# A change to a kernel

A Trainium2 kernel in raw Bass. Each change is traced through the code before it is run; then its result is given, and at the end why.

## The inputs

From the reference program:

~~~python
D_MODEL = 1024
BATCH = 1
SEQ = 1024
DEPTH = 1
MLA_HEADS = 8
QK_NOPE = 64
QK_ROPE = 32
V_HEAD = 64
Q_LORA = 256
KV_LORA = 128
ROPE_THETA = 10000.0
Q_BLOCK = 128
MLA_WIDTH = MLA_HEADS * V_HEAD
RWKV_HEADS = 8
RWKV_HEAD = 64
RWKV_WIDTH = RWKV_HEADS * RWKV_HEAD
DECAY_LORA = 64
A_LORA = 64
GATE_LORA = 128
GN_EPS = 64e-5
N_BRANCHES = 2
MIX_WIDTH = MLA_WIDTH + RWKV_WIDTH
FFN_HIDDEN = 2816
CONV_WIDTH = 3
NORM_EPS = 1e-6
MLA_COLS = Q_LORA + KV_LORA + QK_ROPE
RWKV_COLS = 3 * RWKV_WIDTH + A_LORA + 2 * DECAY_LORA + 2 * GATE_LORA
GATE_COLS = N_BRANCHES * D_MODEL
IN_COLS = MLA_COLS + RWKV_COLS + GATE_COLS
N_MIXERS = 4
D_FF = 4 * D_MODEL
RMS_EPS = 1e-6
CONV_KERNEL = 31
SHORT_CONV = 3
FOX_HEADS = 16
FOX_HEAD_DIM = D_MODEL // FOX_HEADS
GLA_HEADS = 4
GLA_DK = D_MODEL // 2
GLA_DV = D_MODEL
GLA_DK_HEAD = GLA_DK // GLA_HEADS
GLA_DV_HEAD = GLA_DV // GLA_HEADS
GLA_GATE_RANK = 16
GLA_TAU = 16.0
GLA_CHUNK = 64
_drawn_inputs = setup_inputs
def setup_inputs(seed=0):
    out = dict(first_inputs(seed))
    for name, value in second_inputs(seed + 1).items():
        if name != "x":
            out[name + "_2"] = value
    return out
def setup_inputs(seed=0):
    import zlib
    import numpy as np
    out = dict(_drawn_inputs(seed))
    spreads = {}
    factors = {'b_gate': 3.178,
     'q_a_norm_g': 8.0,
     'kv_a_norm_g': 8.0,
     'qn_norm_g': 8.0,
     'qr_norm_g': 8.0,
     'kn_norm_g': 8.0,
     'kr_norm_g': 8.0,
     'w2': 64.0,
     'a0': 14.144,
     'ln_x_b': 30.069,
     'ffn_conv_b': 19.98,
     'a_b_in_2': 67.212,
     'a_conv_b_2': 59.531,
     'a_ln_b_2': 86.914,
     'a_b_out_2': 60.801,
     'a2': 3.703,
     'k_k': 24.317,
     'k_a': 8.0,
     'r_k': 4.833,
     'ln_x_g': 8.0,
     'norm_ffn_g': 5.502,
     'mix_norm_2': 26.4,
     'mlp_norm_2': 3.738,
     'a_ln_g_2': 32.294}
    for name, (base, spread) in spreads.items():
        noise = np.random.default_rng([zlib.crc32(name.encode()), seed]).standard_normal(out[name].shape)
        drawn = base * np.exp(spread * noise) if base else spread * noise
        out[name] = __import__('jax').numpy.asarray(drawn.astype(out[name].dtype))
    for name, factor in factors.items():
        out[name] = (out[name] * factor).astype(out[name].dtype)
    return out
~~~

## The kernel

This version passes the check below. Parts that the changes do not touch are left out, as marked.

~~~python
import math
import numpy as np
import concourse.bass as bass
from concourse import mybir
F32 = mybir.dt.float32
F32R = mybir.dt.float32r
I32 = mybir.dt.int32
OP = mybir.AluOpType
AF = mybir.ActivationFunctionType
AX = mybir.AxisListType.X
S = 1024
KB = 1024
KAPPA = math.exp(-0.5)
VC = {}
def _vcols():
    at = 0
    for name, n in (("norm_mix_g", 8), ("b_gate", 16), ("mu_p", 16), ("mu_n", 16), ("qn_g", 1), ("kn_g", 1),
                    ("q_a_g", 2), ("kv_a_g", 1), ("norm_ffn_g", 8), ("conv_w", 66), ("conv_b", 22),
                    ("mix_norm", 8), ("mlp_norm", 8), ("a_b_in", 16), ("a_conv_w", 248), ("a_conv_b", 8),
                    ("a_ln_g", 8), ("a_ln_b", 8), ("a_b_out", 8)):
        VC[name] = at
        at += n
    return at
NV = _vcols()
ROWS = ["a0", "w0f", "w0b", "k_k", "k_a", "r_k", "ln_g", "ln_b"]
CC = {}
def _ccols():
    at = 0
    for name, n in (("ident", 128), ("ones", 128), ("id64", 64), ("ones2", 2), ("tri", 4 * 128), ("smask", 2 * 256),
                    ("lmask", 4 * 64), ("bm", 64), ("id16", 16), ("bd", 128), ("invf", 16), ("mhalf", 24), ("qscale", 1)):
        CC[name] = at
        at += n
    return at
NC_ = _ccols()
def constants():
# ... lines 36 to 40 left out
    c[:, CC["id64"]:CC["id64"] + 64] = np.tile(np.eye(64), (2, 1))
# ... lines 42 to 67 left out
PANELS = (["mla0", "mla1"] + [f"rw{i}" for i in range(8)] + [f"gt{i}" for i in range(8)] + ["uq", "ukv"]
# ... lines 69 to 72 left out
PIX = {n: i for i, n in enumerate(PANELS)}
CUT = 700
NPE = 5
TILES = (0, 7, 1, 6, 2, 5, 3, 4)
ATT = 0.50
class Engine:
    def __init__(self, sem):
        self.sem, self.n, self.ops, self.seen = sem, 0, [], {}
    def wait(self, *toks):
        for t in toks:
            if t is None:
                continue
            if isinstance(t, list):
                self.wait(*t)
                continue
            sem, val = t
            if self.seen.get(sem.name, 0) < val:
                self.seen[sem.name] = val
                self.ops.append(lambda e, sem=sem, val=val: e.wait_ge(sem, val))
    def do(self, fn, sig=True):
        if not sig:
            self.ops.append(fn)
            return None
        self.n += 1
        self.ops.append(lambda e: fn(e).then_inc(self.sem, 1))
        return (self.sem, self.n)
    def tt(self, out, a, b, op, sig=True):
        return self.do(lambda e: e.tensor_tensor(out, a, b, op), sig)
    def ts(self, out, a, s1, s2, op0, op1=None, sig=True):
        if op1 is None:
            return self.do(lambda e: e.tensor_scalar(out, a, s1, None, op0), sig)
        return self.do(lambda e: e.tensor_scalar(out, a, s1, s2, op0, op1), sig)
    def stt(self, out, a, s, b, op0, op1, sig=True):
        return self.do(lambda e: e.scalar_tensor_tensor(out=out, in0=a, scalar=s, in1=b, op0=op0, op1=op1), sig)
    def copy(self, out, a, sig=True):
        return self.do(lambda e: e.tensor_copy(out, a), sig)
    def red(self, out, a, op, sig=True, negate=False):
        return self.do(lambda e: e.tensor_reduce(out, a, AX, op, negate=negate), sig)
    def recip(self, out, a, sig=True):
        return self.do(lambda e: e.reciprocal(out, a), sig)
    def memset(self, out, v, sig=True):
        return self.do(lambda e: e.memset(out, v), sig)
    def act(self, out, a, f, scale=1.0, bias=0.0, accum=None, sig=True):
        if accum is None:
            return self.do(lambda e: e.activation(out, a, f, bias=bias, scale=scale), sig)
        return self.do(lambda e: e.activation(out, a, f, bias=bias, scale=scale, accum_out=accum), sig)
    def mm(self, out, lhsT, rhs, start, stop, sig=False, free=False):
        return self.do(lambda e: e.matmul(out, lhsT, rhs, start=start, stop=stop, skip_group_check=free), sig)
    def tr(self, out, a, ident, sig=False):
        return self.do(lambda e: e.transpose(out, a, ident), sig)
class Dma:
    def __init__(self, eng, sems):
        self.eng, self.sems, self.k, self.last = eng, sems, 0, {}
    def go(self, out, in_):
        i = self.k % len(self.sems)
        n = self.k // len(self.sems) + 1
        self.k += 1
        sem = self.sems[i]
        if n > 1:
            self.eng.wait((sem, 16 * (n - 1)))
        self.eng.ops.append(lambda e: e.dma_start(out, in_).then_inc(sem, 16))
        self.last[i] = (sem, 16 * n)
        return (sem, 16 * n)
class Banks:
    def __init__(self, aps):
        self.aps, self.free, self.k = aps, [[] for _ in aps], 0
    def take(self, pe):
        i = self.k % len(self.aps)
        self.k += 1
        pe.wait(*self.free[i])
        return i, self.aps[i]
    def done(self, i, *toks):
        self.free[i] = list(toks)
def build(nc, A, out, dbg=None):
    base = -(-nc.sbuf_base // 64) * 64
    def sb(name, kb, shape, dt=F32):
        return nc.alloc_sbuf_tensor_at(name, shape, dt, offset=base + int(kb * 1024))
    T = Engine(nc.alloc_semaphore("s_pe"))
    V = Engine(nc.alloc_semaphore("s_dve"))
    C = Engine(nc.alloc_semaphore("s_act"))
    G = Engine(nc.alloc_semaphore("s_pool"))
    P = Engine(nc.alloc_semaphore("s_sp"))
    ld = Dma(P, [nc.alloc_semaphore(f"s_ld{i}") for i in range(16)])
    st = Dma(G, [nc.alloc_semaphore(f"s_st{i}") for i in range(8)])
    ps = nc.alloc_psum_tensor("ps", [128, 4096], F32)
    bank = [ps[:, 512 * i:512 * (i + 1)] for i in range(8)]
    cc = sb("cc", 195, [128, NC_])
    vc = sb("vc", 195 + 9, [128, NV])
    t_cc = ld.go(cc[:, :], A["consts"])
    t_vc = ld.go(vc[:, :], A["vecs"])
    def K(name, n, o=0):
        return cc[:, CC[name] + o:CC[name] + o + n]
    def vec(name, i=0, p0=0, p1=128):
        return vc[p0:p1, VC[name] + i:VC[name] + i + 1]
    ident, ones = K("ident", 128), K("ones", 128)
    raw = [sb(f"raw{i}", 8 * i, [128, 2048]) for i in range(3)]
    whi = [sb(f"whi{i}", 24 + 16 * i, [128, 2048], F32R) for i in range(2)]
    wlo = [sb(f"wlo{i}", 32 + 16 * i, [128, 2048], F32R) for i in range(2)]
    NP = len(PANELS)
    p_ld, p_sp, p_pe = [None] * NP, [None] * NP, [None] * NP
    state = {"ld": 0, "sp": 0, "end": PIX["wo0"]}
    def load_panels(upto):
        while state["ld"] < min(upto, state["end"]):
            i = state["ld"]
            if i >= 3:
                P.wait(p_sp[i - 3])
            p_ld[i] = ld.go(raw[i % 3][:, :], A["panels"][i])
            state["ld"] += 1
    def split_panels(upto, after=()):
        while state["sp"] < min(upto, state["end"]):
            i = state["sp"]
            load_panels(i + 1)
            C.wait(p_ld[i], p_pe[i - 2] if i >= 2 else None, *after)
            hi = C.act(whi[i % 2][:, :], raw[i % 3][:, :], AF.Copy)
            V.wait(p_ld[i], hi)
            lo = V.tt(wlo[i % 2][:, :], raw[i % 3][:, :], whi[i % 2][:, :].bitcast(F32), OP.subtract)
            p_sp[i] = [hi, lo]
            state["sp"] += 1
            load_panels(i + 3)
    def panel(i):
        split_panels(i + 1)
        T.wait(p_sp[i])
        return whi[i % 2], wlo[i % 2]
    def panel_done(i, tok):
        p_pe[i] = tok
        split_panels(i + 3)
    Hhi = sb("Hhi", 56, [128, 8, S], F32R)
    Hlo = sb("Hlo", 88, [128, 8, S], F32R)
    xT = sb("xT", 120, [128, 8, S])
    ring = Banks(bank)
    def hs(h):
        return slice(512 * h, 512 * (h + 1))
    def cm(w, wcols, mov, kcs, sig=True):
        n0, n1 = wcols
        M = n1 - n0
        b = [ring.take(T) for _ in range(2)]
        for x, kc in enumerate(kcs):
            wk = kc if not isinstance(kc, tuple) else kc[0]
            mk = kc if not isinstance(kc, tuple) else kc[1]
            for q, (wi, mi) in enumerate(((0, 0), (0, 1), (1, 0))):
                for h in range(2):
                    last = x == len(kcs) - 1 and q == 2
                    tok = T.mm(b[h][1][0:M, :], w[wi][:, wk, n0:n1], mov[mi][:, mk, 512 * h:512 * (h + 1)],
                               start=(x == 0 and q == 0), stop=last, sig=last)
                    if last:
                        b[h] = (b[h][0], b[h][1], tok)
        return b
    def split(src, hi, lo, toks_in, toks_free, eng):
        C.wait(toks_in, toks_free)
        a = C.act(hi, src, AF.Copy)
        eng.wait(toks_in, toks_free, a)
        b = eng.tt(lo, src, hi.bitcast(F32), OP.subtract)
        return [a, b]
    def cms(outs, mov, t_mov):
        bs = [[ring.take(T) for _ in range(2)] for _ in outs]
        for kc in range(8):
            T.wait(t_mov[kc])
            for x, (w, (n0, n1)) in enumerate(outs):
                for q, (wi, mi) in enumerate(((0, 0), (0, 1), (1, 0))):
                    for h in range(2):
                        last = kc == 7 and q == 2
                        tok = T.mm(bs[x][h][1][0:n1 - n0, :], w[wi][:, kc, n0:n1],
                                   mov[mi][:, kc, 512 * h:512 * (h + 1)], start=kc == 0 and q == 0, stop=last, sig=last)
                        if last:
                            bs[x][h] = (bs[x][h][0], bs[x][h][1], tok)
        return bs
    def rms(gname, tmp, rs, t_x, t_h, t_rs=None):
        b = [ring.take(T) for _ in range(2)]
        out_t, t_mm = [], [None, None]
        for kc in range(8):
            t = tmp[kc % 2]
            C.wait(t_x[kc], t_mm[kc % 2], t_vc)
            a = C.act(t, xT[:, kc, :], AF.Square)
            T.wait(a, t_cc)
            for h in range(2):
                t_mm[kc % 2] = T.mm(b[h][1], ones, t[:, 512 * h:512 * (h + 1)], kc == 0, kc == 7, sig=h == 1)
            C.wait(t_h)
            a = C.act(Hhi[:, kc, :], xT[:, kc, :], AF.Copy, scale=vec(gname, kc))
            V.wait(t_x[kc], t_vc, t_h, a)
            v = V.stt(Hlo[:, kc, :], xT[:, kc, :], vec(gname, kc), Hhi[:, kc, :].bitcast(F32), OP.mult, OP.subtract)
            out_t.append([a, v])
        V.wait(t_mm[1], t_rs)
        for h in range(2):
            v = V.ts(rs[:, 512 * h:512 * (h + 1)], b[h][1], 1.0 / KB, 1e-6, OP.mult, OP.add)
            ring.done(b[h][0], v)
        C.wait(v)
        a = C.act(rs, rs, AF.Sqrt)
        V.wait(a)
        return out_t, V.recip(rs, rs)
    scr = {}
    def dram(name, shape):
        scr[name] = nc.dram_tensor(name, shape, F32, kind="Internal").ap()
        return scr[name]
    stores = []
    t_x = [ld.go(xT[:, kc, :], A["xT"][:, kc, :]) for kc in range(8)]
    load_panels(3)
    tmp = [sb(f"tmp{i}", 152 + 4 * i, [128, S])[:, :] for i in range(2)]
    rs = sb("rs", 160, [128, S])[:, :]
    mlac = sb("mlac", 164, [128, 8, 416])
    ub = [sb(f"ub{i}", 177.5 + 4.25 * i, [128, S + 2]) for i in range(2)]
    so = [sb(f"so{i}", 186.25 + 4 * i, [128, S]) for i in range(2)]
    c0 = sb("c0", 194.5, [128, 16])
    V.wait(t_vc)
    v = V.tt(c0[:, :], vc[:, VC["mu_p"]:VC["mu_p"] + 16], vc[:, VC["mu_n"]:VC["mu_n"] + 16], OP.add)
    V.wait(v)
    t_c0 = V.ts(c0[:, :], c0[:, :], -1.0, 1.0, OP.mult, OP.add)
    t_pad = []
    for i in range(2):
        V.memset(ub[i][:, 0:1], 0.0)
        t_pad.append(V.memset(ub[i][:, S + 1:S + 2], 0.0))
    t_H, t_rs = rms("norm_mix_g", tmp, rs, t_x, [])
    rst = sb("rst", 194.625, [128, 8])
    V.wait(t_rs, t_H)
    v = V.tt(tmp[0].rearrange("p (j t) -> p j t", j=8), rs.rearrange("p (j t) -> p j t", j=8),
             ident[:, None, :].broadcast_to([128, 8, 128]), OP.mult)
    V.wait(v)
    t_rst = V.red(rst[:, :], tmp[0].rearrange("p (j t) -> p j t", j=8), OP.add)
    t_mlac = [[None, None] for _ in range(8)]
    for i in range(2):
        whi_, wlo_ = panel(PIX[f"mla{i}"])
        W = [x[:, 0:8 * 208].rearrange("p (k n) -> p k n", k=8) for x in (whi_, wlo_)]
        bs, toks = [None] * 8, [None] * 8
        for js in (range(6), range(6, 8)):
            for j in js:
                bs[j] = ring.take(T)
            for kc in range(8):
                T.wait(t_H[kc])
                for j in js:
                    for q, (mi, wi) in enumerate(((0, 0), (0, 1), (1, 0))):
                        tok = T.mm(bs[j][1][:, 0:208], (Hhi, Hlo)[mi][:, kc, 128 * j:128 * (j + 1)], W[wi][:, kc, :],
                                   kc == 0 and q == 0, kc == 7 and q == 2, sig=kc == 7 and q == 2)
                    toks[j] = tok
        for j in range(8):
            C.wait(toks[j], t_rst)
            a = C.act(mlac[:, j, 208 * i:208 * (i + 1)], bs[j][1][:, 0:208], AF.Copy, scale=rst[:, j:j + 1])
            t_mlac[j][i] = a
            ring.done(bs[j][0], a)
        panel_done(PIX[f"mla{i}"], tok)
    rwt = dram("rwt", [16, 128, S])
    RW = [(i // 2, 128 * (i % 2), 128) for i in range(12)] + [(6, 0, 128), (6, 128, 64), (7, 0, 128), (7, 128, 128)]
    t_so = [None, None]
    t_ub = [None, None]
    t_rw = []
    for ch in range(16):
        pi, n0, M = RW[ch]
        i = PIX[f"rw{pi}"]
        whi_, wlo_ = panel(i)
        nn = 192 if pi == 6 else 256
        W = [x[:, 0:8 * nn].rearrange("p (k n) -> p k n", k=8) for x in (whi_, wlo_)]
        b = cm(W, (n0, n0 + M), (Hhi, Hlo), range(8))
        if n0 == 128:
            panel_done(i, b[1][2])
        u, o = ub[ch % 2], so[ch % 2]
        V.wait(t_ub[ch % 2], t_pad[ch % 2], t_rs, b[0][2])
        a = V.tt(u[0:M, 1:513], b[0][1][0:M, :], rs[0:M, 0:512], OP.mult)
        ring.done(b[0][0], a)
        V.wait(b[1][2])
        a = V.tt(u[0:M, 513:1025], b[1][1][0:M, :], rs[0:M, 512:1024], OP.mult)
        ring.done(b[1][0], a)
        V.wait(a, t_so[ch % 2], t_c0, t_pad[ch % 2])
        v = V.ts(o[0:M, :], u[0:M, 1:S + 1], c0[0:M, ch:ch + 1], None, OP.mult)
        V.wait(v)
        v = V.stt(o[0:M, :], u[0:M, 0:S], vec("mu_p", ch, 0, M), o[0:M, :], OP.mult, OP.add)
# ... lines 336 to 355 left out
    qgs = sb("qgs", 157, [128, 1])
    P.wait(t_H, t_rst)
    t_pos = ld.go(pos[:, :], A["pos"])
    t_rg = ld.go(rg[:, :, :], A["rgain"][None, :, :].broadcast_to([128, 2, 32]))
    cs = sb("cs", 152, [128, 2, 8, 16])
    ang = sb("ang", 153, [128, 128])[:, :]
    kk_ = sb("kk_", 153.5, [128, 128])[:, :]
    rr = sb("rr", 154, [128, 128])[:, :]
    posf = sb("posf", 154.5, [128, 8])[:, :]
    V.wait(t_pos, t_H, t_rst, v)
    v = V.copy(posf, pos[:, :])
    V.wait(v, t_cc)
    v = V.tt(ang.rearrange("p (j f) -> p j f", j=8), posf[:, :, None].broadcast_to([128, 8, 16]),
             K("invf", 16)[:, None, :].broadcast_to([128, 8, 16]), OP.mult)
    MAGIC = 12582912.0
    V.wait(v)
    v = V.ts(kk_, ang, 1.0 / (2 * math.pi), MAGIC, OP.mult, OP.add)
    V.wait(v)
    v = V.ts(kk_, kk_, -MAGIC, None, OP.add)
    c1 = 6.28125
    c2 = 2 * math.pi - c1
# ... lines 377 to 384 left out
    V.wait(v)
    v = V.ts(ang, rr, math.pi / 2, -2 * math.pi, OP.is_gt, OP.mult)
    V.wait(v)
    v = V.tt(ang, ang, rr, OP.add)
    V.wait(v)
    v = V.ts(ang, ang, math.pi / 2, lim, OP.add, OP.min)
    V.wait(v)
    v = V.ts(ang, ang, -lim, None, OP.max)
    v2 = V.ts(rr, rr, lim, -lim, OP.min, OP.max)
    C.wait(v, v2)
    a = C.act(cs[:, 0, :, :].rearrange("p j f -> p (j f)"), ang, AF.Sin)
    t_cs = C.act(cs[:, 1, :, :].rearrange("p j f -> p (j f)"), rr, AF.Sin)
    V.wait(t_vc)
    t_qgs = V.tt(qgs[:, :], vec("qn_g"), K("qscale", 1), OP.mult)
    ss = sm[:, 0:24].rearrange("p (j n) -> p j n", j=8)
    rsd = sm[:, 32:56].rearrange("p (j n) -> p j n", j=8)
    t_ss = []
    for j in range(8):
        C.wait(t_mlac[j], t_ub)
        for n, (o, w) in enumerate(((0, 256), (256, 128), (384, 32))):
            a = C.act(sq[:, o + 416 * (j % 2):o + 416 * (j % 2) + w], mlac[:, j, o:o + w], AF.Square,
                      accum=ss[:, j, n:n + 1])
        C.wait(t_ss[-1] if t_ss else None)
        t_ss.append(a)
    V.wait(a)
    for n, w in enumerate((256, 128, 32)):
        v = V.ts(ss[:, :, n:n + 1], ss[:, :, n:n + 1], 1.0 / w, 1e-6, OP.mult, OP.add)
    G.wait(v, t_cc)
    g = G.tt(sm[:, 32:56], sm[:, 0:24], K("mhalf", 24), OP.pow)
    V.wait(g)
    for j in range(8):
        for n, (o, w) in enumerate(((0, 256), (256, 128), (384, 32))):
            v = V.ts(mlac[:, j, o:o + w], mlac[:, j, o:o + w], rsd[:, j, n:n + 1], None, OP.mult)
    def rope(out, src, n, j, t_in, scratch, gain, eng):
        x = scratch[:, 0:32 * n].rearrange("p (n c) -> p n c", n=n)
        m1 = scratch[:, 32 * n:64 * n].rearrange("p (n c) -> p n c", n=n)
        m2 = scratch[:, 64 * n:96 * n].rearrange("p (n c) -> p n c", n=n)
        cb = cs[:, 0, j:j + 1, :].broadcast_to([128, n, 16])
        sb_ = cs[:, 1, j:j + 1, :].broadcast_to([128, n, 16])
        eng.wait(t_in, t_rg, t_cs)
        a_ = eng.tt(x, src, rg[:, gain:gain + 1, :].broadcast_to([128, n, 32]), OP.mult)
# ... lines 426 to 438 left out
    for ch in range(16):
        i = PIX[f"gt{ch // 2}"]
        whi_, wlo_ = panel(i)
        W = [x[:, :].rearrange("p (k n) -> p k n", k=8) for x in (whi_, wlo_)]
# ... lines 443 to 458 left out
    if dbg and dbg[0] == "p1":
        P.wait(t_rw, t_gt, [x for y in t_mlac for x in y])
        P.wait(ld.go(dbg[1]["mlac"], mlac[:, :, :]))
        for c in range(16):
            m = 64 if c == 13 else 128
# ... lines 464 to 469 left out
    QN = sb("QN", 80, [128, 3, 8, 96])
    KN = sb("KN", 89, [128, 3, 8, 96])
    Vs = sb("Vs", 128, [128, 4, 512])
    QTs = [sb(f"QTs{i}", 136 + 8 * i, [96, 2, 8, 128]) for i in range(2)]
    QS = [sb(f"QS{i}", (186, 16)[i], [128, 768]) for i in range(2)]
    KS = [sb(f"KS{i}", (189, 19)[i], [128, 1024]) for i in range(2)]
# ... lines 476 to 478 left out
    for h in range(2):
        for n in range(3):
            gcol = vec("q_a_g", n) if n < 2 else vec("kv_a_g")
            b, ap = ring.take(T)
            for q in range(4):
                tok = T.tr(ap[:, 128 * q:128 * (q + 1)], mlac[:, 4 * h + q, 128 * n:128 * (n + 1)], ident,
                           sig=q == 3)
            C.wait(tok, t_vc, t_Hread)
            hi = cThi[:, n, 512 * h:512 * (h + 1)]
            V.wait(tok)
# ... lines 489 to 502 left out
    def load_a(n):
        if n >= 8:
            return
        j = TILES[n]
        tj = slice(128 * j, 128 * (j + 1))
        P.wait(t_cmr[n - 2] if n >= 2 else None)
        t_cm[n] = ld.go(cmt[n % 2][:, :, :], rwt[0:12, :, tj].rearrange("c p t -> p c t"))
        t_lo[n] = [ld.go(lot[n % 2][:, 0, :], rwt[12, :, tj]), ld.go(lot[n % 2][0:64, 1, :], rwt[13, 0:64, tj]),
                   ld.go(lot[n % 2][:, 2:4, :], rwt[14:16, :, tj].rearrange("c p t -> p c t"))]
# ... lines 512 to 531 left out
        done = []
# ... lines 533 to 546 left out
    def heads_in(j):
# ... lines 548 to 550 left out
        for kc in range(2):
# ... lines 552 to 560 left out
        QS_, KS_ = QS[j % 2], KS[j % 2]
# ... lines 562 to 617 left out
    def fence(stores=True):
        toks = [(E.sem, E.n) for E in (T, V, C, G)] + list(ld.last.values())
        if stores:
            toks += list(st.last.values())
        for E in (T, V, C, G, P):
            E.wait(*toks)
    fence()
    ring.free = [[] for _ in range(8)]
    NF = 10
    rwf = dram("rwf", [8, 128, NF * 512])
    F = [sb(f"F{i}", 20 * i, [128, NF, 512]) for i in range(2)]
    wa = [sb(f"wa{i}", 56 + 16 * i, [128, 8, 512]) for i in range(2)]
    sma = sb("sma", 88, [128, 64])
    def row(name):
        return rows[:, ROWS.index(name), :]
    def heads(x):
        return x.rearrange("p (h c) -> p h c", h=8)
    def over(x, n=64):
        return x[:, :, None].broadcast_to([128, 8, n])
# ... lines 637 to 727 left out
    ring = Banks(bank[0:4])
# ... lines 729 to 764 left out
    D = [Dir(0, 42, 76, 84, 92), Dir(1, 93.75, 154, 186, 162)]
    HH = [(e, p) for e in range(2) for p in range(4)]
    def load_b(d, step):
        if step >= 8:
            return
        x, j = D[d], (step if d == 0 else 7 - step)
        o = L2[d][step % 2]
        P.wait(x.done[step - 2] if step >= 2 else None, t_Fst[j])
        x.tL2[step] = [ld.go(o[:, 0:2, :].rearrange("p f c -> p (f c)"), rwf[j][:, 4 * 512:6 * 512]),
                       ld.go(o[:, 2, :], rwf[j][:, (7 + 2 * d) * 512:(8 + 2 * d) * 512])]
        o = L1[d]
        P.wait(x.rd.get("L1"))
        x.tL[step] = [ld.go(o[:, 0:4, :].rearrange("p f c -> p (f c)"), rwf[j][:, 0:4 * 512]),
                      ld.go(o[:, 4, :], rwf[j][:, (6 + 2 * d) * 512:(7 + 2 * d) * 512])]
# ... lines 779 to 783 left out
    def cols(n):
        return slice(64 * n, 64 * (n + 1))
    def group(d, step):
# ... lines 787 to 830 left out
        for n, (src, tk) in enumerate(((x.At, tA), (x.Bt, tB), (x.Rt, tR), (x.Kt, tK))):
# ... lines 832 to 835 left out
            E = C if n % 2 == 0 else V
# ... lines 837 to 919 left out
        def part(ap, lev, s):
            b_ = 1 << lev
            if len(ap.shape) == 2:
                return ap.rearrange("p (g s b) -> p g s b", s=2, b=b_)[:, :, s, :]
            return ap.rearrange("p h (g s b) -> p h g s b", s=2, b=b_)[:, :, :, s, :]
        def packed(ap, lev):
            return ap[:, 0:256].rearrange("p (h g b) -> p h g b", h=8, b=1 << lev)
        Ys = (x.Y, x.Y2)
        T.wait(rd["X"])
        for lev in (4, 5):
            Y = Ys[lev % 2]
# ... lines 931 to 1055 left out
        x.done[step] = [g, tokO, x.tS, tK]
    qk = [sb(f"qk{i}", 8 * i, [96, 2, S]) for i in range(2)]
    Pb = [sb(f"Pb{i}", 16 + 4 * i, [128, S]) for i in range(2)]
    PT = sb("PT", 24, [128, 8, 256])
# ... lines 1060 to 1064 left out
    def attention():
# ... lines 1066 to 1071 left out
        def load_qk(h):
            if h < 8:
                P.wait(t_S[8 * h - 9] if h >= 2 else None)
                t_qk[h] = ld.go(qk[h % 2][:, :, :], qkd[:, :, h, :].rearrange("m p t -> p m t"))
        def load_v(h):
            if h < 8:
                P.wait(t_O[8 * h - 9] if h >= 2 else None)
                t_Vh[h] = ld.go(Vh[h % 2][:, :, :], vds[:, :, 64 * h:64 * (h + 1)])
        def turn(u, half):
# ... lines 1081 to 1085 left out
            E = (V, C)[half]
# ... lines 1087 to 1137 left out
    def both(d):
        for step in range(8):
            yield from group(d, step)
# ... lines 1141 to 1152 left out
    for _ in att:
        pass
    fence()
    ring = Banks(bank)
    state["end"] = NP
    OB = sb("OB", 178, [128, 8, 512])
# ... lines 1159 to 1162 left out
    for j in range(8):
        V.wait(t_o1[j])
        t_OBw.append(V.tt(OB[:, j, :], OB[:, j, :], OB2[:, j, :], OP.add))
    if dbg and dbg[0] == "rwb":
        P.wait(t_OBw)
        P.wait(ld.go(dbg[1]["ob"], OB[:, :, :]))
# ... lines 1169 to 1171 left out
    t_OA2 = [ld.go(OA2[:, n, :], oas[n]) for n in range(4)]
    load_panels(PIX["wo0"] + 3)
    t_oT = [split(OA2[:, n, :], Hhi[:, n, :], Hlo[:, n, :], t_OA2[n], [], V) for n in range(4)]
    T.wait(t_OBw)
    for n in range(4):
        for h in range(2):
            b, ap = ring.take(T)
            for q in range(4):
                tok = T.tr(ap[:, 128 * q:128 * (q + 1)], OB[:, 4 * h + q, 128 * n:128 * (n + 1)], ident,
                           sig=q == 3)
            s_ = split(ap, Hhi[:, 4 + n, 512 * h:512 * (h + 1)], Hlo[:, 4 + n, 512 * h:512 * (h + 1)], tok, [], V)
# ... lines 1183 to 1194 left out
    def load_gl(i):
        if i < 16:
            n, h = seq[i]
            P.wait(t_glr[i % 2])
            t_gl[i % 2] = [ld.go(gl[i % 2][k], gts[8 * k + n][:, 512 * h:512 * (h + 1)]) for k in range(2)]
    load_gl(0)
    for n in range(8):
        i = PIX[f"wo{n // 2}"]
        whi_, wlo_ = panel(i)
        W = [x[:, :].rearrange("p (k n) -> p k n", k=8) for x in (whi_, wlo_)]
# ... lines 1205 to 1209 left out
        for h in range(2):
# ... lines 1211 to 1222 left out
            t_mix[n][h] = g
    t_H = [split(mix[:, n, :], Hhi[:, n, :], Hlo[:, n, :], t_mix[n], t_wo, V) for n in range(8)]
    xs = [sb(f"xs{i}", 164 + 4 * i, [128, S])[:, :] for i in range(2)]
    t_xs = [None, None]
    t_xsr = [None, None]
    t_x = [None] * 8
    def load_xs(n):
        if n < 8:
            P.wait(t_xsr[n % 2])
            t_xs[n % 2] = ld.go(xs[n % 2], A["xT"][:, n, :])
    P.wait(t_oT)
    load_xs(0)
    for n in range(8):
        i = PIX[f"mg{n // 2}"]
        whi_, wlo_ = panel(i)
        W = [x[:, :].rearrange("p (k n) -> p k n", k=8) for x in (whi_, wlo_)]
        if n == 0:
            W2 = [x[:, :].rearrange("p (k n) -> p k n", k=8) for x in panel(i + 1)]
            first = cms([(W, (0, 128)), (W, (128, 256)), (W2, (0, 128)), (W2, (128, 256))], (Hhi, Hlo), t_H)
        b = first[n] if n < 4 else cm(W, (128 * (n % 2), 128 * (n % 2) + 128), (Hhi, Hlo), range(8))
        if n % 2:
            panel_done(i, b[1][2])
        load_xs(n + 1)
        V.wait(t_xs[n % 2])
        for h in range(2):
            V.wait(b[h][2])
            v = V.tt(xT[:, n, 512 * h:512 * (h + 1)], b[h][1], xs[n % 2][:, 512 * h:512 * (h + 1)], OP.add)
            ring.done(b[h][0], v)
        t_xsr[n % 2] = v
        t_x[n] = v
    t_Hr = b[1][2]
    if dbg and dbg[0] == "x1":
        P.wait(t_x)
        P.wait(ld.go(dbg[1]["x1"], xT[:, :, :]))
        return finish(nc, T, V, C, G, P, ld, st)
    tmp2 = [sb(f"tmq{i}", 172 + 4 * i, [128, S])[:, :] for i in range(2)]
    rs2 = sb("rs2", 198, [128, S])[:, :]
    C.wait(t_oT)
    t_H, t_rs = rms("norm_ffn_g", tmp2, rs2, t_x, t_Hr)
    aH = [sb(f"aH{i}", 152 + 16 * i, [128, 2, S], F32R) for i in range(2)]
    aL = [sb(f"aL{i}", 160 + 16 * i, [128, 2, S], F32R) for i in range(2)]
    gp = sb("gp", 184, [128, S + 2])
    cv = sb("cv", 188.5, [128, S])[:, :]
    t_act = {}
    t_down = {}
    t_gp = None
    t_cv = None
    V.wait(t_H)
    V.memset(gp[:, 0:1], 0.0)
    t_pad2 = V.memset(gp[:, S + 1:S + 2], 0.0)
    C.wait(t_H)
    def down(name, b, tp):
        i = PIX[f"{name}{b}"]
        whi_, wlo_ = panel(i)
        W = [x[:, :].rearrange("p (k n) -> p k n", k=2) for x in (whi_, wlo_)]
        T.wait(t_act[b])
        for n in range(8):
            o = cm(W, (128 * n, 128 * n + 128), (aH[b % 2], aL[b % 2]), range(2))
            for h in range(2):
                V.wait(o[h][2], t_x[n])
                v_ = V.tt(xT[:, n, 512 * h:512 * (h + 1)], o[h][1], xT[:, n, 512 * h:512 * (h + 1)], OP.add)
                ring.done(o[h][0], v_)
            t_x[n] = v_
        t_down[b] = o[1][2]
        panel_done(i, o[1][2])
    for blk in range(11):
        t_act[blk] = []
        for k in range(2):
            ch = 2 * blk + k
            i = PIX[f"f{'ab'[k]}{blk}"]
            whi_, wlo_ = panel(i)
            W = [x[:, :].rearrange("p (k n) -> p k n", k=8) for x in (whi_, wlo_)]
            if ch == 0:
                W2 = [x[:, :].rearrange("p (k n) -> p k n", k=8) for x in panel(i + 1)]
                bg, bu, bg2 = cms([(W, (0, 128)), (W, (128, 256)), (W2, (0, 128))], (Hhi, Hlo), t_H)
            else:
                bg = bg2 if ch == 1 else cm(W, (0, 128), (Hhi, Hlo), range(8))
                bu = cm(W, (128, 256), (Hhi, Hlo), range(8))
            t_Hr = bu[1][2]
            V.wait(t_gp, t_rs)
            for h in range(2):
                V.wait(bg[h][2])
                a = V.tt(gp[:, 1 + 512 * h:513 + 512 * h], bg[h][1], rs2[:, 512 * h:512 * (h + 1)], OP.mult)
                ring.done(bg[h][0], a)
            V.wait(a, t_cv, t_pad2)
            v = V.ts(cv, gp[:, 0:S], vec("conv_w", 3 * ch), vec("conv_b", ch), OP.mult, OP.add)
            V.wait(v)
            v = V.stt(cv, gp[:, 1:S + 1], vec("conv_w", 3 * ch + 1), cv, OP.mult, OP.add)
            V.wait(v)
            v = V.stt(cv, gp[:, 2:S + 2], vec("conv_w", 3 * ch + 2), cv, OP.mult, OP.add)
            t_gp = v
            C.wait(v)
            a = C.act(cv, cv, AF.Silu)
            G.wait(a, t_rs)
            a = G.tt(cv, cv, rs2, OP.mult)
            V.wait(a)
            for h in range(2):
                V.wait(bu[h][2])
                v = V.tt(cv[:, 512 * h:512 * (h + 1)], bu[h][1], cv[:, 512 * h:512 * (h + 1)], OP.mult)
                ring.done(bu[h][0], v)
            panel_done(i, bu[1][2])
            t_cv = split(cv, aH[blk % 2][:, k, :], aL[blk % 2][:, k, :], v, t_down.get(blk - 2), V)
            t_act[blk].append(t_cv)
        if blk:
            down("fd", blk - 1, None)
    down("fd", 10, None)
    if dbg and dbg[0] == "x2":
        P.wait(t_x)
        P.wait(ld.go(dbg[1]["x1"], xT[:, :, :]))
        return finish(nc, T, V, C, G, P, ld, st)
    C.wait(t_down[10], t_cv)
    V.wait(t_down[10], t_cv)
    t_H, t_rs = rms("mix_norm", tmp2, rs2, t_x, t_Hr, t_cv)
    Y = sb("Yc", 152, [128, 8, S])
    uc = [sb(f"uc{i}", 184 + 4.25 * i, [128, S + 30]) for i in range(2)]
    sg_ = sb("sg_", 192.5, [128, 512])[:, :]
    V.wait(t_H)
    V.memset(uc[0][:, 0:30], 0.0)
    t_pad3 = V.memset(uc[1][:, 0:30], 0.0)
    t_uc = [None, None]
    pp = [sb(f"pp{i}", (196.5, 202.5)[i], [128, S - CUT]) for i in range(2)]
    t_pp = [None, None]
    dg = [sb(f"dg{i}", 180 + 0.5 * i, [128, 128]) for i in range(8)]
    dl = [sb(f"dl{i}", 206 + 0.5 * i, [128, 128]) for i in range(2)]
    t_dg = [None] * 8
    def diag(ch):
        out_ = []
        for k in range(NPE):
            C.wait(t_dg[k])
            out_.append(C.act(dg[k][:, :], ident, AF.Copy, scale=vec("a_conv_w", 31 * ch + 31 - NPE + k)))
        return out_
    def last_taps(ch, t_d):
        b = [ring.take(T) for _ in range(2)]
        t_dl = [None, None]
        for k in range(NPE):
            q = 31 - NPE + k
            w = dg[k] if t_d else dl[k % 2]
            if not t_d:
                C.wait(t_dl[k % 2])
                T.wait(C.act(w[:, :], ident, AF.Copy, scale=vec("a_conv_w", 31 * ch + q)))
            else:
                T.wait(t_d[k])
            T.wait(t_u[ch])
            for h in range(2):
                tok = T.mm(b[h][1], w[:, :], uc[ch % 2][:, 512 * h + q:512 * h + 512 + q],
                           k == 0, k == NPE - 1, sig=h == 1)
            if t_d:
                t_dg[k] = tok
            else:
                t_dl[k % 2] = tok
        return b, tok
    def add_taps(ch, b, tok):
        V.wait(tok, t_Y[ch])
        for h in range(2):
            v = V.tt(Y[:, ch, hs(h)], b[h][1], Y[:, ch, hs(h)], OP.add)
            ring.done(b[h][0], v)
        t_uc[ch % 2], t_Y[ch] = [t_uc[ch % 2], tok], v
    t_sg = None
    t_Y, t_u = [None] * 8, [None] * 8
    C.wait(t_H)
    for ch in range(8):
        i = PIX[f"ci{ch}"]
        whi_, wlo_ = panel(i)
        W = [x[:, :].rearrange("p (k n) -> p k n", k=8) for x in (whi_, wlo_)]
        if ch == 0:
            W2 = [x[:, :].rearrange("p (k n) -> p k n", k=8) for x in panel(i + 1)]
            ba, bg, ba2 = cms([(W, (0, 128)), (W, (128, 256)), (W2, (0, 128))], (Hhi, Hlo), t_H)
        else:
            ba = ba2 if ch == 1 else cm(W, (0, 128), (Hhi, Hlo), range(8))
            bg = cm(W, (128, 256), (Hhi, Hlo), range(8))
        lt = last_taps(ch - 1, t_d) if ch else None
        if ch:
            t_uc[(ch - 1) % 2] = [t_uc[(ch - 1) % 2], lt[1]]
        t_Hr = bg[1][2]
        u = uc[ch % 2]
        for h in range(2):
            V.wait(bg[h][2], t_sg, t_rs)
            v = V.tt(sg_, bg[h][1], rs2[:, hs(h)], OP.mult)
            ring.done(bg[h][0], v)
            C.wait(v)
            a = C.act(sg_, sg_, AF.Sigmoid, bias=vec("a_b_in", 8 + ch))
            uh = u[:, 30 + 512 * h:542 + 512 * h]
            V.wait(ba[h][2], t_uc[ch % 2])
            v = V.tt(uh, ba[h][1], rs2[:, hs(h)], OP.mult)
            ring.done(ba[h][0], v)
            V.wait(v, a)
# ... lines 1409 to 1414 left out
        V.wait(t_sg, t_pad3, t_dg if ch == 7 else None)
        v = V.ts(y, u[:, 0:CUT], vec("a_conv_w", 31 * ch), vec("a_conv_b", ch), OP.mult, OP.add)
        n_ = 31 - NPE
        for q in range(1, n_):
# ... lines 1419 to 1421 left out
        C.wait(t_sg, t_pad3, t_dg if ch == 7 else None)
        g = C.act(y, u[:, CUT:S], AF.Identity, scale=vec("a_conv_w", 31 * ch), bias=vec("a_conv_b", ch))
        for q in range(1, n_):
            C.wait(t_pp[q % 2])
            a = C.act(pp[q % 2][:, :], u[:, CUT + q:S + q], AF.Copy, scale=vec("a_conv_w", 31 * ch + q))
            G.wait(g, a)
            g = G.tt(y, y, pp[q % 2][:, :], OP.add)
# ... lines 1429 to 1437 left out
    th = [sb(f"th{i}", 188 + 2 * i, [128, 512])[:, :] for i in range(3)]
    b = [ring.take(T) for _ in range(2)]
    for ch in range(8):
        T.wait(t_Y[ch])
        for h in range(2):
            tok = T.mm(b[h][1], ones, Y[:, ch, hs(h)], ch == 0, ch == 7, sig=h == 1)
    V.wait(tok)
    for h in range(2):
        v = V.ts(mrs[:, hs(h)], b[h][1], 1.0 / KB, None, OP.mult)
        ring.done(b[h][0], v)
    t_mu = v
    b = [ring.take(T) for _ in range(2)]
    t_th = [None] * 3
    k = 0
    t_Yc = [None] * 8
    for ch in range(8):
        E = G if ch in (2, 5, 7) else V
        E.wait(t_mu)
        t_Yc[ch] = E.tt(Y[:, ch, :], Y[:, ch, :], mrs, OP.subtract)
        for h in range(2):
            C.wait(t_Yc[ch], t_th[k % 3])
            a = C.act(th[k % 3], Y[:, ch, hs(h)], AF.Square)
            T.wait(a)
            t_th[k % 3] = T.mm(b[h][1], ones, th[k % 3], ch == 0, ch == 7, sig=True)
            k += 1
    V.wait(t_th, t_Yc)
    for h in range(2):
        v = V.ts(mrs[:, hs(h)], b[h][1], 1.0 / KB, 1e-6, OP.mult, OP.add)
        ring.done(b[h][0], v)
    C.wait(v)
    a = [C.act(mrs[:, hs(h)], mrs[:, hs(h)], AF.Sqrt) for h in range(2)]
    for h in range(2):
        V.wait(a[h])
        v = V.recip(mrs[:, hs(h)], mrs[:, hs(h)])
    V.wait(v)
    t_H = []
    t_Yn = [None] * 8
    for ch in range(8):
        E = G if ch in (2, 4, 6) else V
        E.wait(v)
        t_Yn[ch] = E.tt(Y[:, ch, :], Y[:, ch, :], mrs, OP.mult)
    for ch in range(8):
        C.wait(t_Yn[ch])
        a = C.act(Y[:, ch, :], Y[:, ch, :], AF.Silu, scale=vec("a_ln_g", ch), bias=vec("a_ln_b", ch))
        t_H.append(split(Y[:, ch, :], Hhi[:, ch, :], Hlo[:, ch, :], a, t_Hr, V))
    for n in range(8):
        i = PIX[f"co{n // 2}"]
        whi_, wlo_ = panel(i)
        W = [x[:, :].rearrange("p (k n) -> p k n", k=8) for x in (whi_, wlo_)]
        if n == 0:
            W2 = [x[:, :].rearrange("p (k n) -> p k n", k=8) for x in panel(i + 1)]
            first = cms([(W, (0, 128)), (W, (128, 256)), (W2, (0, 128)), (W2, (128, 256))], (Hhi, Hlo), t_H)
        b = first[n] if n < 4 else cm(W, (128 * (n % 2), 128 * (n % 2) + 128), (Hhi, Hlo), range(8))
        if n % 2:
            panel_done(i, b[1][2])
        for h in range(2):
            V.wait(b[h][2], t_x[n])
            v = V.stt(xT[:, n, hs(h)], b[h][1], vec("a_b_out", n), xT[:, n, hs(h)], OP.add, OP.add)
            ring.done(b[h][0], v)
        t_x[n] = v
    t_Hr = b[1][2]
    if dbg and dbg[0] == "x3":
        P.wait(t_x)
        P.wait(ld.go(dbg[1]["x1"], xT[:, :, :]))
        return finish(nc, T, V, C, G, P, ld, st)
    t_H, t_rs = rms("mlp_norm", tmp2, rs2, t_x, t_Hr)
    rt = [sb(f"rt{i}", 184 + 4 * i, [128, S])[:, :] for i in range(2)]
    t_rt = [None, None]
    t_act.clear()
    t_down.clear()
    C.wait(t_H)
    V.wait(t_H)
    for blk in range(16):
        t_act[blk] = []
        i = PIX[f"mu{blk}"]
        whi_, wlo_ = panel(i)
        W = [x[:, :].rearrange("p (k n) -> p k n", k=8) for x in (whi_, wlo_)]
        if blk == 0:
            bs = cms([(W, (0, 128)), (W, (128, 256))], (Hhi, Hlo), t_H)
        else:
            bs = [cm(W, (128 * k, 128 * k + 128), (Hhi, Hlo), range(8)) for k in range(2)]
        ra = []
        for k in range(2):
            V.wait(t_rt[k], t_rs)
            for h in range(2):
                V.wait(bs[k][h][2])
                v = V.stt(rt[k][:, hs(h)], bs[k][h][1], 0.0, rs2[:, hs(h)], OP.max, OP.mult)
                ring.done(bs[k][h][0], v)
            ra.append(v)
        panel_done(i, bs[1][1][2])
        for k in range(2):
            C.wait(ra[k])
            v = C.act(rt[k], rt[k], AF.Square)
            t_rt[k] = split(rt[k], aH[blk % 2][:, k, :], aL[blk % 2][:, k, :], v, t_down.get(blk - 2), V)
            t_act[blk].append(t_rt[k])
        if blk:
            down("md", blk - 1, None)
    down("md", 15, None)
    for n in range(8):
        P.wait(t_x[n])
        ld.go(out[:, n, :], xT[:, n, :])
    return finish(nc, T, V, C, G, P, ld, st)
def finish(nc, T, V, C, G, P, ld, st):
    with nc.Block() as block:
        @block.tensor
        def _(e):
            for f in T.ops:
                f(e)
        @block.vector
        def _(e):
            for f in V.ops:
                f(e)
        @block.scalar
        def _(e):
            for f in C.ops:
                f(e)
        @block.gpsimd
        def _(e):
            for f in G.ops:
                f(e)
            for sem, v in st.last.values():
                e.wait_ge(sem, v)
        @block.sync
        def _(e):
            for f in P.ops:
                f(e)
            for sem, v in ld.last.values():
                e.wait_ge(sem, v)
def lay_out(x, positions, norm_mix_g, w_in, b_gate, q_a_norm_g, kv_a_norm_g, w_uq, w_ukv, qn_norm_g,
            qr_norm_g, kn_norm_g, kr_norm_g, shift_mu, w0, w2, a0, a2, g2, k_k, k_a, r_k, ln_x_g,
            ln_x_b, w_o, w_merge, norm_ffn_g, w_ffn_gate, w_ffn_up, ffn_conv_w, ffn_conv_b, w_ffn_down,
            mix_norm_2, mlp_norm_2, mlp_w1_2, mlp_w2_2, a_w_in_2, a_b_in_2, a_conv_w_2, a_conv_b_2,
            a_ln_g_2, a_ln_b_2, a_w_out_2, a_b_out_2, **unused):
    ar = {}
    x = np.asarray(x)
    ar["xT"] = np.ascontiguousarray(x[0].T.reshape(8, 128, S).transpose(1, 0, 2))
    ar["consts"] = constants()
    V = np.zeros((128, NV), np.float32)
    def put(name, v):
        v = np.asarray(v)
        n = v.shape[0] // 128
        V[:, VC[name]:VC[name] + n] = v.reshape(n, 128).T
    def cols(name, i, v):
        V[:v.shape[0], VC[name] + i] = v
    put("norm_mix_g", norm_mix_g[0])
    put("b_gate", np.asarray(b_gate)[0].reshape(-1))
    cuts = [128 * i for i in range(13)] + [1664, 1728, 1856, 1984]
# ... lines 1585 to 1593 left out
    put("kv_a_g", kv_a_norm_g[0])
    put("norm_ffn_g", norm_ffn_g[0])
    for c in range(22):
        for m in range(3):
            cols("conv_w", 3 * c + m, np.asarray(ffn_conv_w)[0, m, 128 * c:128 * (c + 1)])
    put("conv_b", ffn_conv_b[0])
    put("mix_norm", mix_norm_2[0])
    put("mlp_norm", mlp_norm_2[0])
    put("a_b_in", a_b_in_2[0])
    for c in range(8):
# ... lines 1604 to 1610 left out
    PW = np.zeros((len(PANELS), 128, 2048), np.float32)
    def pan(name, *ws):
        w = np.concatenate([np.asarray(w) for w in ws], axis=1)
        k = w.shape[0] // 128
        w = w.reshape(k, 128, -1).transpose(1, 0, 2).reshape(128, -1)
        PW[PIX[name], :, :w.shape[1]] = w
# ... lines 1617 to 1619 left out
    R = wi[:, 416:2400]
# ... lines 1621 to 1661 left out
def kernel(**inputs):
    import concourse.bacc as _bacc
    from concourse.bass_utils import run_bass_kernel_spmd as _run
    arrays = lay_out(**inputs)
    nc = _bacc.Bacc("TRN2", target_bir_lowering=False, num_devices=1)
    args = {n: nc.dram_tensor(f"in_{n}", a.shape, mybir.dt.from_np(a.dtype), kind="ExternalInput").ap()
            for n, a in arrays.items()}
    out = nc.dram_tensor("out_y", (128, 8, S), F32, kind="ExternalOutput").ap()
    build(nc, args, out)
    r = _run(nc, [{f"in_{n}": a for n, a in arrays.items()}], core_ids=[0])
    y = r.results[0]["out_y"]
    return np.ascontiguousarray(y.transpose(2, 1, 0).reshape(1, S, KB))
~~~

## The check

Each version is built for the chip and then run in the instruction-level simulator with its race detector on. The run must end, and the outputs must be finite and agree with the reference within bounds. A version can fail by a data race, a semaphore race, a deadlock, NaN or inf, wrong values, a read of memory that it has not written, or a refusal by the build. The simulator fills memory that was never written with NaN and refuses most reads of bytes that still belong to an earlier tile.

## Change 1, to the kernel above

~~~diff
--- before.py
+++ after.py
@@ -158,7 +158,6 @@
     bank = [ps[:, 512 * i:512 * (i + 1)] for i in range(8)]
     cc = sb("cc", 195, [128, NC_])
     vc = sb("vc", 195 + 9, [128, NV])
-    t_cc = ld.go(cc[:, :], A["consts"])
     t_vc = ld.go(vc[:, :], A["vecs"])
     def K(name, n, o=0):
         return cc[:, CC[name] + o:CC[name] + o + n]
@@ -237,34 +236,44 @@
                             bs[x][h] = (bs[x][h][0], bs[x][h][1], tok)
         return bs
     def rms(gname, tmp, rs, t_x, t_h, t_rs=None):
-        b = [ring.take(T) for _ in range(2)]
-        out_t, t_mm = [], [None, None]
+        out_t, t_sum = [], [None, None]
         for kc in range(8):
-            t = tmp[kc % 2]
-            C.wait(t_x[kc], t_mm[kc % 2], t_vc)
+            t = tmp[kc % 2] if kc else rs
+            C.wait(t_x[kc], t_sum[kc % 2], t_rs, t_vc)
             a = C.act(t, xT[:, kc, :], AF.Square)
-            T.wait(a, t_cc)
-            for h in range(2):
-                t_mm[kc % 2] = T.mm(b[h][1], ones, t[:, 512 * h:512 * (h + 1)], kc == 0, kc == 7, sig=h == 1)
+            if kc:
+                G.wait(a, t_sum)
+                t_sum[kc % 2] = G.tt(rs, rs, t, OP.add)
+            else:
+                t_sum[1] = a
             C.wait(t_h)
             a = C.act(Hhi[:, kc, :], xT[:, kc, :], AF.Copy, scale=vec(gname, kc))
             V.wait(t_x[kc], t_vc, t_h, a)
             v = V.stt(Hlo[:, kc, :], xT[:, kc, :], vec(gname, kc), Hhi[:, kc, :].bitcast(F32), OP.mult, OP.subtract)
             out_t.append([a, v])
-        V.wait(t_mm[1], t_rs)
-        for h in range(2):
-            v = V.ts(rs[:, 512 * h:512 * (h + 1)], b[h][1], 1.0 / KB, 1e-6, OP.mult, OP.add)
-            ring.done(b[h][0], v)
-        C.wait(v)
-        a = C.act(rs, rs, AF.Sqrt)
-        V.wait(a)
-        return out_t, V.recip(rs, rs)
+        def finish_rs():
+            b = [ring.take(T) for _ in range(2)]
+            T.wait(t_sum, t_cc)
+            for h in range(2):
+                tok = T.mm(b[h][1], ones, rs[:, hs(h)], True, True, sig=True)
+            V.wait(tok)
+            for h in range(2):
+                v = V.ts(rs[:, hs(h)], b[h][1], 1.0 / KB, 1e-6, OP.mult, OP.add)
+                ring.done(b[h][0], v)
+            C.wait(v)
+            a = C.act(rs, rs, AF.Sqrt)
+            V.wait(a)
+            return V.recip(rs, rs)
+        return out_t, finish_rs
     scr = {}
     def dram(name, shape):
         scr[name] = nc.dram_tensor(name, shape, F32, kind="Internal").ap()
         return scr[name]
     stores = []
-    t_x = [ld.go(xT[:, kc, :], A["xT"][:, kc, :]) for kc in range(8)]
+    t_x = [ld.go(xT[:, kc, :], A["xT"][:, kc, :]) for kc in range(4)]
+    load_panels(1)
+    t_x += [ld.go(xT[:, kc, :], A["xT"][:, kc, :]) for kc in range(4, 8)]
+    t_cc = ld.go(cc[:, :], A["consts"])
     load_panels(3)
     tmp = [sb(f"tmp{i}", 152 + 4 * i, [128, S])[:, :] for i in range(2)]
     rs = sb("rs", 160, [128, S])[:, :]
@@ -280,13 +289,7 @@
     for i in range(2):
         V.memset(ub[i][:, 0:1], 0.0)
         t_pad.append(V.memset(ub[i][:, S + 1:S + 2], 0.0))
-    t_H, t_rs = rms("norm_mix_g", tmp, rs, t_x, [])
-    rst = sb("rst", 194.625, [128, 8])
-    V.wait(t_rs, t_H)
-    v = V.tt(tmp[0].rearrange("p (j t) -> p j t", j=8), rs.rearrange("p (j t) -> p j t", j=8),
-             ident[:, None, :].broadcast_to([128, 8, 128]), OP.mult)
-    V.wait(v)
-    t_rst = V.red(rst[:, :], tmp[0].rearrange("p (j t) -> p j t", j=8), OP.add)
+    t_H, finish_rs = rms("norm_mix_g", tmp, rs, t_x, [])
     t_mlac = [[None, None] for _ in range(8)]
     for i in range(2):
         whi_, wlo_ = panel(PIX[f"mla{i}"])
@@ -302,6 +305,15 @@
                         tok = T.mm(bs[j][1][:, 0:208], (Hhi, Hlo)[mi][:, kc, 128 * j:128 * (j + 1)], W[wi][:, kc, :],
                                    kc == 0 and q == 0, kc == 7 and q == 2, sig=kc == 7 and q == 2)
                     toks[j] = tok
+            if i or js[0]:
+                continue
+            t_rs = finish_rs()
+            rst = sb("rst", 194.625, [128, 8])
+            V.wait(t_rs, t_H)
+            v = V.tt(tmp[0].rearrange("p (j t) -> p j t", j=8), rs.rearrange("p (j t) -> p j t", j=8),
+                     ident[:, None, :].broadcast_to([128, 8, 128]), OP.mult)
+            V.wait(v)
+            t_rst = V.red(rst[:, :], tmp[0].rearrange("p (j t) -> p j t", j=8), OP.add)
         for j in range(8):
             C.wait(toks[j], t_rst)
             a = C.act(mlac[:, j, 208 * i:208 * (i + 1)], bs[j][1][:, 0:208], AF.Copy, scale=rst[:, j:j + 1])
@@ -1258,7 +1270,7 @@
     tmp2 = [sb(f"tmq{i}", 172 + 4 * i, [128, S])[:, :] for i in range(2)]
     rs2 = sb("rs2", 198, [128, S])[:, :]
     C.wait(t_oT)
-    t_H, t_rs = rms("norm_ffn_g", tmp2, rs2, t_x, t_Hr)
+    t_H, finish_rs = rms("norm_ffn_g", tmp2, rs2, t_x, t_Hr)
     aH = [sb(f"aH{i}", 152 + 16 * i, [128, 2, S], F32R) for i in range(2)]
     aL = [sb(f"aL{i}", 160 + 16 * i, [128, 2, S], F32R) for i in range(2)]
     gp = sb("gp", 184, [128, S + 2])
@@ -1295,6 +1307,7 @@
             if ch == 0:
                 W2 = [x[:, :].rearrange("p (k n) -> p k n", k=8) for x in panel(i + 1)]
                 bg, bu, bg2 = cms([(W, (0, 128)), (W, (128, 256)), (W2, (0, 128))], (Hhi, Hlo), t_H)
+                t_rs = finish_rs()
             else:
                 bg = bg2 if ch == 1 else cm(W, (0, 128), (Hhi, Hlo), range(8))
                 bu = cm(W, (128, 256), (Hhi, Hlo), range(8))
@@ -1332,7 +1345,7 @@
         return finish(nc, T, V, C, G, P, ld, st)
     C.wait(t_down[10], t_cv)
     V.wait(t_down[10], t_cv)
-    t_H, t_rs = rms("mix_norm", tmp2, rs2, t_x, t_Hr, t_cv)
+    t_H, finish_rs = rms("mix_norm", tmp2, rs2, t_x, t_Hr, t_cv)
     Y = sb("Yc", 152, [128, 8, S])
     uc = [sb(f"uc{i}", 184 + 4.25 * i, [128, S + 30]) for i in range(2)]
     sg_ = sb("sg_", 192.5, [128, 512])[:, :]
@@ -1387,6 +1400,7 @@
         if ch == 0:
             W2 = [x[:, :].rearrange("p (k n) -> p k n", k=8) for x in panel(i + 1)]
             ba, bg, ba2 = cms([(W, (0, 128)), (W, (128, 256)), (W2, (0, 128))], (Hhi, Hlo), t_H)
+            t_rs = finish_rs()
         else:
             ba = ba2 if ch == 1 else cm(W, (0, 128), (Hhi, Hlo), range(8))
             bg = cm(W, (128, 256), (Hhi, Hlo), range(8))
@@ -1500,7 +1514,7 @@
         P.wait(t_x)
         P.wait(ld.go(dbg[1]["x1"], xT[:, :, :]))
         return finish(nc, T, V, C, G, P, ld, st)
-    t_H, t_rs = rms("mlp_norm", tmp2, rs2, t_x, t_Hr)
+    t_H, finish_rs = rms("mlp_norm", tmp2, rs2, t_x, t_Hr)
     rt = [sb(f"rt{i}", 184 + 4 * i, [128, S])[:, :] for i in range(2)]
     t_rt = [None, None]
     t_act.clear()
@@ -1514,6 +1528,7 @@
         W = [x[:, :].rearrange("p (k n) -> p k n", k=8) for x in (whi_, wlo_)]
         if blk == 0:
             bs = cms([(W, (0, 128)), (W, (128, 256))], (Hhi, Hlo), t_H)
+            t_rs = finish_rs()
         else:
             bs = [cm(W, (128 * k, 128 * k + 128), (Hhi, Hlo), range(8)) for k in range(2)]
         ra = []
~~~

### Trace

1. The diff, in order.
   - `t_cc = ld.go(cc...)` moves from before `t_vc` to after the eight xT loads.
   - `rms`: square kc=0 goes into `rs`, and later squares are added into `rs` on GpSimd. The two `ring.take` calls, the ones matmul, Sqrt and recip move into a returned `finish_rs`.
   - The load order becomes xT 0-3, panel 0, xT 4-7, consts, panels 1-2.
   - In the mla loop, `finish_rs()` and the `rst` computation now run after the first six token tiles of i=0.
   - The other three norms call `finish_rs()` after their first `cms`: FFN ch 0, conv ch 0, MLP blk 0.

2. Load order. `Dma` has 16 semaphores. The starting transfers number 1 (vc) + 4 + 1 + 3... recounted as 1 + 4 + 1 + 4 + 1 + 2 = 13, so each semaphore's first use carries one transfer and waits for 16. `load_panels(1)` sets `state["ld"]` to 1, and `load_panels(3)` issues only 1 and 2. No panel is loaded twice.

3. Does anything read `cc` before consts land? `rms` itself no longer touches `ones`. `finish_rs` has `T.wait(t_sum, t_cc)` before the ones matmul. The `ident` read on V for `rst` waits `t_rs`, which follows that matmul through V, C and V. `t_cc` is a name in `build` bound before any call of `finish_rs`. `c0` reads only `vc`, behind `V.wait(t_vc)`. Ordered.

4. The running sum.
   - kc=0: C writes `rs` (a0), `t_sum=[None,a0]`.
   - kc=1: C waits a0 and writes `tmp[1]`. G waits a1 and a0, then adds, giving g1.
   - kc=2: C writes `tmp[0]`, its first use. G waits a2 and g1, giving g2.
   - kc=3: C waits `t_sum[1]=g1`, the reader of `tmp[1]`.
   - kc=7: C waits g5. At the end `t_sum=[g6,g7]`, and T waits both.

   The GpSimd additions wait on each other by semaphore. All operands are fp32 in SBUF, so GpSimd may take them. The sum over kc followed by one ones matmul gives the same total over 1024 rows.

5. Is `rs2` written too early, now that ScalarE writes it at kc=0? It lies at 198..202 KiB.
   - `NC_` is 128+128+64+2+512+512+256+64+16+128+16+24+1 = 1851 columns. `rs2` covers columns 768 to 1791, which leaves `ident` and `ones` (0 to 255) intact.
   - norm_ffn: C waits `t_x[0]`, a V token after the merge products, hence after all of `t_mix`. The tensors of that phase in left-out lines cannot be placed.
   - mix_norm: `t_rs=t_cv` is now in C's wait and follows the GpSimd and Vector reads of `rs2`.
   - mlp_norm: `t_rs` is None, but `t_x[0]` is a V token counted after every printed V read of `rs2` in the `ci` loop, since each such read increments the same semaphore.

   The printed accesses are ordered.

6. Do reuses of `tmp` now collide with GpSimd reads? `tmp[0]` is overwritten by V for `rst` after `t_rs`, which includes g6. `tmp2` at 172..180 is overlapped by `aH[1]`, `aL[1]` and `Yc`. Their writes follow V operations that waited `t_rs`, except norm_ffn's and MLP's blk 0 stores at 152..168, which do not touch it. Closed.

7. PSUM banks in the first phase. `Banks.take` uses `i = self.k % len(self.aps)` and waits `self.free[i]`, which is filled only by `done`. Before the change `rms` took banks 0,1 and marked them done with the V token. Tiles j=0..5 then had banks 2..7, and j=6,7 had 0,1 behind that token. Each tile had its own bank.

   Now, with i=0:
   - At the mla loop `ring.k` is 0, since `rms` takes nothing and `panel` takes nothing.
   - `js=range(6)`: `bs[0]..bs[5]` get banks 0..5, k=6. Matmuls run, `toks[0..5]` set.
   - `if i or js[0]: continue`: i=0 and js[0]=0, so the block runs. `finish_rs` takes banks 6 and 7, k=8, then marks both done.
   - `js=range(6,8)`: `bs[6]` takes 8 % 8 = bank 0 and `bs[7]` takes bank 1.

8. Is there a wait before j=6 writes bank 0? `free[0]` is still `[]`: `ring.done(bs[j][0], a)` for j=0 is only called in the `for j in range(8)` evacuation loop after both `js` groups. So `pe.wait(*[])` adds nothing. `T.wait(t_H[kc])` is about the H operands and is already satisfied from the first group. T proceeds straight from the ones matmuls to `T.mm(bs[6][1][:, 0:208], ..., kc == 0 and q == 0, ...)` in bank 0.

   The other party is `C.act(mlac[:, 0, ...], bs[0][1][:, 0:208], ...)`, reading bank 0 after `C.wait(toks[0], t_rst)`. `toks[0]` precedes the second group, and `t_rst` depends on T only up to the ones matmuls. Nothing makes C wait for j=6 before reading j=0, nor T wait for C. A ScalarE read and TensorE writes hit the same columns of one bank, unordered. The Trainium skill's PSUM page calls two engines on one bank and quadrant at once a collision error that hardware does not arbitrate. Bank 1 has the same pair, j=1 against j=7.

   Beyond the ordering, T most likely overwrites tile 0 while V and C still compute `rs` and `rst`. Columns of `mlac` tiles 0 and 1 would then hold partial or complete values of tiles 6 and 7.

9. Does the wrap hurt elsewhere? For i=1, k=10: j=0..7 take banks 2..7,0,1 with the C tokens from `done`, eight distinct banks. FFN ch 0: `cms` takes six and `finish_rs` two, eight distinct. The next `bu` takes the bank pair of `bg`, marked done by then. Conv ch 0 has the same 6+2, and MLP has 4+2. Only the first mla pass holds six banks, adds two, then takes two more: ten takes over eight banks.

10. Could a hang come first? T waits on g6/g7, G on C's squares, C on xT loads and G's additions. None of these waits for `finish_rs`. The mla0 split follows the squares on C. No cycle.

11. Weighing. The addition chain, constants and `rs2` reuse hold on the printed lines. The bank wrap exists on every schedule, since T's second group and C's evacuation of tiles 0 and 1 share no wait. With a race detector on, it should be reported before values are compared. Wrong values are the consequence behind it. The forecast is a data race on PSUM bank 0 in the first mla panel.

Verdict before the run: it fails with a data race (chance of passing: 3 in 100).

### Result

The version failed with a data race.

~~~text
PsumBankConflict: PSUM bank conflict (core 0): Activation READ(ps) and the earlier PE WRITE(ps) both use PSUM bank 0, partitions 0-31, and nothing orders them: the earlier instruction is PE instruction #191 and engine Activation is only synchronized with PE instructions through #146.
Prior Instruction I-416 :  PE Matmult out=[dt.float32@ps_set:[[4096, 128], [1, 208]]] in=[dt.float32r@whi0_54_set+1456:[[2048, 128], [1, 208]], dt.float32r@Hlo_59_set+7936:[[8192, 128], [1, 128]]] start_tensor_calc=False stop_tensor_calc=True tile_size=(128, 128) tile_position=(0, 0)  update:S[s_pe]++1
Current Instruction I-24132 : ACT Activation wait:S[s_dve]>=20 out=[dt.float32@mlac_64_set:[[3328, 128], [1, 208]]] in=[dt.float32@ps_set:[[4096, 128], [1, 208]], 0, dt.float32@rst_70_set:[[8, 128], [1, 1]], 0] func=ActivationFunctionType.Copy  update:S[s_act]++1
~~~

## Trying a fix

Steps 7 and 8 found it. PE #146 is the second ones matmul (6 × 24 + 2); #191 is tile 6's last (146 + 7 × 6 + 3; `Hlo` offset 7936 = 7 × 1024 + 768). Activation reads tile 0. Tiles must be evacuated and released before the second group takes banks 0 and 1.

~~~diff
--- before.py
+++ after.py
@@ -306,18 +306,17 @@
                                    kc == 0 and q == 0, kc == 7 and q == 2, sig=kc == 7 and q == 2)
                     toks[j] = tok
-            if i or js[0]:
-                continue
-            t_rs = finish_rs()
-            rst = sb("rst", 194.625, [128, 8])
-            V.wait(t_rs, t_H)
-            v = V.tt(tmp[0].rearrange("p (j t) -> p j t", j=8), rs.rearrange("p (j t) -> p j t", j=8),
-                     ident[:, None, :].broadcast_to([128, 8, 128]), OP.mult)
-            V.wait(v)
-            t_rst = V.red(rst[:, :], tmp[0].rearrange("p (j t) -> p j t", j=8), OP.add)
-        for j in range(8):
-            C.wait(toks[j], t_rst)
-            a = C.act(mlac[:, j, 208 * i:208 * (i + 1)], bs[j][1][:, 0:208], AF.Copy, scale=rst[:, j:j + 1])
-            t_mlac[j][i] = a
-            ring.done(bs[j][0], a)
+            if i == 0 and js[0] == 0:
+                t_rs = finish_rs()
+                rst = sb("rst", 194.625, [128, 8])
+                V.wait(t_rs, t_H)
+                v = V.tt(tmp[0].rearrange("p (j t) -> p j t", j=8), rs.rearrange("p (j t) -> p j t", j=8),
+                         ident[:, None, :].broadcast_to([128, 8, 128]), OP.mult)
+                V.wait(v)
+                t_rst = V.red(rst[:, :], tmp[0].rearrange("p (j t) -> p j t", j=8), OP.add)
+            for j in js:
+                C.wait(toks[j], t_rst)
+                a = C.act(mlac[:, j, 208 * i:208 * (i + 1)], bs[j][1][:, 0:208], AF.Copy, scale=rst[:, j:j + 1])
+                t_mlac[j][i] = a
+                ring.done(bs[j][0], a)
         panel_done(PIX[f"mla{i}"], tok)
     rwt = dram("rwt", [16, 128, S])
~~~

Each group now ends with its copies and `ring.done`, so `ring.take` for tiles 6 and 7 makes TensorE wait for the copies of tiles 0 and 1. Those copies need `t_rst`, whose ones matmuls are already ahead in TensorE's queue, so no cycle arises. The second pass still uses eight distinct banks, and `tok` still names the last matmul. The remaining risk is a fault hidden behind this one, such as the early write of `rs2` against left-out tensors. Chance of passing: 88 in 100.

The patched version passed the check.

The run confirms that the race is gone and that no second fault shows in the simulator; the patched version was not run on a chip. The patch cures the fault. TensorE now starts tiles 6 and 7 only after the copies of tiles 0 and 1, so their overlap with the `rs` and `rst` work is given up. "Tiles must be evacuated" holds for tiles 0 and 1 alone, since tiles 6 and 7 take no other bank.

## Why change 1 failed

The ring protects a bank only if the `done` of its last holder is called before the next `take` of that bank. The deferred `rms` leaves banks 0 to 7 to six tiles and `finish_rs`, so the next lap meets an empty `free[0]`. In the original kernel `rms` took banks 0 and 1 first and released them behind its V token, leaving eight tiles on eight banks.

A chip would be harmed: the code lets tile 6 overwrite tile 0 before it is read.

The trace in hindsight. The forecast was right. Steps 7 and 8 decided it.

Step 6 is false in "except norm_ffn's and MLP's blk 0 stores": those also follow V operations behind `V.wait(t_gp, t_rs)` and `V.wait(t_rt[k], t_rs)`.

Step 9 is false in "banks 2..7,0,1 with the C tokens from `done`": banks 6 and 7 carry the V tokens of `finish_rs`; the other six carry C tokens.

Step 8's bank 1 pair (j=1 against j=7) is not named by the message, but follows from the same code. Step 5 rested partly on left-out lines. The patched version keeps the running sum, the moved constants load and the early `rs2` write, and passes, which settles those doubts for the checker.

To carry over. When a change moves or adds takes from a rotating bank ring, count, for each holder of a bank, the takes from its own to its `done`: past the number of banks, a take meets a free list that is empty or left from an earlier lap, and adds no wait for the tile that still holds the bank.
